# A change to a kernel

A Trainium2 kernel in Tile. Each change is traced through the code before it is run; then its result is given, and at the end why.

## The inputs

From the reference program:

~~~python
D_MODEL = 2048
BATCH = 1
SEQ = 256
DEPTH = 2
GRID_W = 64
N_MIXERS = 2
HEAD_DIM = 128
A_HEADS = 16
A_KV_HEADS = 4
ROPE_THETA = 10000.0
A_Q_BLOCK = 128
A_QKV_WIDTH = (A_HEADS + 2 * A_KV_HEADS) * HEAD_DIM
B_GROUPS = ((128, 1), (512, 4), (2048, 16))
B_HEADS_PER_GROUP = 8
B_Q_BLOCK = 64
B_WIDTH = len(B_GROUPS) * B_HEADS_PER_GROUP * HEAD_DIM
B_QKV_WIDTH = 3 * B_WIDTH
REL_BUCKETS = 32
REL_MAX_DISTANCE = 1024
D_FF = 5632
CONV_WIDTH = 3
EPS = 1e-6
NEG_INF = -1e30
N_A_LAYERS = (DEPTH + 1) // 2
N_B_LAYERS = DEPTH // 2
kernel_name = "hybrid_axial_gqa_dilated_convffn_encoder"
_drawn_inputs = setup_inputs
def setup_inputs(seed: int = 0) -> dict:
    key = jax.random.key(seed)
    ks = jax.random.split(key, 16)
    f32 = jnp.float32
    nrm = lambda k, shape, sc: jax.random.normal(k, shape, f32) * sc
    return {
        "x": jax.random.normal(ks[0], (BATCH, SEQ, D_MODEL), f32),
        "a_w_qkv": nrm(ks[1], (N_A_LAYERS, D_MODEL, A_QKV_WIDTH), D_MODEL ** -0.5),
        "a_w_o": nrm(ks[2], (N_A_LAYERS, A_HEADS * HEAD_DIM, D_MODEL), (A_HEADS * HEAD_DIM) ** -0.5),
        "a_q_gain": 1.0 + nrm(ks[3], (N_A_LAYERS, HEAD_DIM), 0.02),
        "a_k_gain": 1.0 + nrm(ks[4], (N_A_LAYERS, HEAD_DIM), 0.02),
        "b_w_qkv": nrm(ks[5], (N_B_LAYERS, D_MODEL, B_QKV_WIDTH), D_MODEL ** -0.5),
        "b_w_o": nrm(ks[6], (N_B_LAYERS, B_WIDTH, D_MODEL), B_WIDTH ** -0.5),
        "rel_bias": nrm(ks[7], (REL_BUCKETS, len(B_GROUPS) * B_HEADS_PER_GROUP), 0.5),
        "mix_norm": 1.0 + nrm(ks[8], (DEPTH, D_MODEL), 0.02),
        "ffn_norm": 1.0 + nrm(ks[9], (DEPTH, D_MODEL), 0.02),
        "w_up": nrm(ks[10], (DEPTH, D_MODEL, 2 * D_FF), D_MODEL ** -0.5),
        "conv_w": nrm(ks[11], (DEPTH, CONV_WIDTH, 2 * D_FF), CONV_WIDTH ** -0.5),
        "conv_b": nrm(ks[12], (DEPTH, 2 * D_FF), 0.01),
        "w_down": nrm(ks[13], (DEPTH, D_FF, D_MODEL), D_FF ** -0.5),
        "final_norm": 1.0 + nrm(ks[14], (D_MODEL,), 0.02),
    }
def setup_inputs(seed=0):
    import zlib
    import numpy as np
    out = dict(_drawn_inputs(seed))
    spreads = {}
    factors = {'a_q_gain': 8.0,
     'a_k_gain': 8.0,
     'mix_norm': 8.0,
     'conv_b': 5.507,
     'final_norm': 21.625,
     'ffn_norm': 4.929,
     'rel_bias': 3.565}
    for name, (base, spread) in spreads.items():
        noise = np.random.default_rng([zlib.crc32(name.encode()), seed]).standard_normal(out[name].shape)
        drawn = base * np.exp(spread * noise) if base else spread * noise
        out[name] = __import__('jax').numpy.asarray(drawn.astype(out[name].dtype))
    for name, factor in factors.items():
        out[name] = (out[name] * factor).astype(out[name].dtype)
    return out
~~~

## The kernel

This version passes the check below.

~~~python
from contextlib import ExitStack
import concourse.bass as bass
import concourse.tile as tile
from concourse import mybir
from concourse._compat import with_exitstack
F32 = mybir.dt.float32
F32R = mybir.dt.float32r
AF = mybir.ActivationFunctionType
ALU = mybir.AluOpType
AX = mybir.AxisListType
P = 128
D = 2048
NT = 256
NKT = D // P
EPS = 1e-6
NPAIR = 11
NROW = 32 * NPAIR
HALVES = ((0, 6), (6, 11))
SCALE = 128.0 ** -0.5
NRAW, NHL = 4, 4
AHEAD = 60
NWARM = 9
@with_exitstack
def tile_encoder(ctx: ExitStack, tc: tile.TileContext, x, xT, w_a, w_ao, q_gain, k_gain, w_b, w_bo,
                 rel_bias, gains, w_up, conv, w_down, final_norm, rope, ident_c, onehot, out):
    nc = tc.nc
    PS = bass.MemoryType.PSUM
    cpool = ctx.enter_context(tc.tile_pool(name="cpool", bufs=1))
    hpool = ctx.enter_context(tc.tile_pool(name="hpool", bufs=1))
    spool = ctx.enter_context(tc.tile_pool(name="spool", bufs=1))
    small = ctx.enter_context(tc.tile_pool(name="small", bufs=2))
    accp = ctx.enter_context(tc.tile_pool(name="accp", bufs=4, space=PS))
    psp = ctx.enter_context(tc.tile_pool(name="psp", bufs=4, space=PS))
    dpool = ctx.enter_context(tc.tile_pool(name="dpool", bufs=1, space=bass.MemoryType.DRAM))
    ident = cpool.tile([P, P], F32, name="ident")
    gain = cpool.tile([P, 4, NKT], F32, name="gain")
    nhalf = cpool.tile([P, 8], F32, name="nhalf")
    act0 = cpool.tile([P, 8], F32, name="act0")
    nc.gpsimd.memset(nhalf, -0.5)
    ones = cpool.tile([P, P], F32, name="ones")
    nc.gpsimd.memset(ones, 1.0)
    nc.scalar.dma_start(gain, gains)
    nc.scalar.activation(act0, nhalf, AF.Copy)
    nc.gpsimd.dma_start(ident, ident_c)
    h = hpool.tile([P, 2, D], F32, name="h")
    uid = [0]
    def nm(s):
        uid[0] += 1
        return f"{s}_{uid[0]}"
    def ps_tile():
        return psp.tile([P, 512], F32, tag="ps", name=nm("ps"))
    turn = [0]
    def copy(o, i):
        turn[0] ^= 1
        if turn[0]:
            nc.scalar.activation(o, i, AF.Copy)
        else:
            nc.vector.tensor_copy(o, i)
    pending, spare = [], []
    half = [False]
    def start(gen):
        if next(gen, StopIteration) is not StopIteration:
            pending.append(gen)
    def step(mid=False):
        if mid and not half[0]:
            return
        half[0] = False
        while pending:
            at = next(pending[0], StopIteration)
            if at is not StopIteration:
                half[0] = at == "half"
                return
            pending.pop(0)
        if mid:
            return
        if spare and next(spare[0], StopIteration) is StopIteration:
            spare.pop(0)
    def drain(keep=0):
        while len(pending) > keep:
            step()
    def feed_T(acc, lhs, w, n, hh, kgs, first, last):
        raws = []
        for kg in kgs:
            raw = spool.tile([P, 2, 512], F32, tag="raw", name=nm("raw"), bufs=NRAW)
            raws.append(raw.rearrange("p a c -> p (a c)").rearrange("p (k c) -> p k c", c=NT))
            src = w[n, kg].rearrange("p (k c) -> p k c", c=512)[:, :, hh * NT:(hh + 1) * NT]
            nc.sync.dma_start(raws[-1], src)
        for i, kg in enumerate(kgs):
            wh = spool.tile([P, 2, 512], F32R, tag="wh", name=nm("wh"), bufs=NHL)
            wl = spool.tile([P, 2, 512], F32R, tag="wl", name=nm("wl"), bufs=NHL)
            wh, wl = (t.rearrange("p a c -> p (a c)").rearrange("p (k c) -> p k c", c=NT) for t in (wh, wl))
            rk = raws[i]
            with tc.high_priority(offset=AHEAD):
                nc.scalar.activation(wh, rk, AF.Copy)
                nc.vector.tensor_tensor(wl, rk, wh.bitcast(F32), ALU.subtract)
            begin, end = first and i == 0, last and i == len(kgs) - 1
            order = [(kt, j) for kt in range(4) for j in range(2)]
            for n_run, low in enumerate((False, True) if kg % 2 == 0 else (True, False)):
                fin = end and n_run == 1
                for kt, j in sorted(order, key=lambda o: o[1]) if fin else order:
                    c = slice(j * P, (j + 1) * P)
                    st, sp = begin and n_run == 0 and kt == 0, fin and kt == 3
                    if low:
                        nc.tensor.matmul(acc[j][:, :NT], wl[:, kt, c], lhs[4 * kg + kt][0], start=st, stop=sp)
                    else:
                        nc.tensor.matmul(acc[j], wh[:, kt, c], lhs[4 * kg + kt][2], start=st, stop=sp)
            step()
    def half_raw():
        return spool.tile([P, 2, 512], F32, tag="raw", name=nm("raw"), bufs=NRAW)
    def half_hl():
        return [spool.tile([P, 2, 512], F32R, tag=t, name=nm(t), bufs=NHL) for t in ("wh", "wl")]
    def round_raw(hl, r, c):
        nc.scalar.activation(hl[0][:, c], r[:, c], AF.Copy)
        nc.vector.tensor_tensor(hl[1][:, c], r[:, c], hl[0][:, c].bitcast(F32), ALU.subtract)
    def mm_kt(accs, lhs, kg, hls, m, kt, first, last, skewed=False):
        (wh, wl), j = hls[kt // 2], kt % 2
        xh, xl = lhs[4 * kg + kt][:2]
        c = slice(m * P, (m + 1) * P)
        terms = [(xh, wh), (xl, wh), (xh, wl)] if skewed else [(xh, wh), (xh, wl), (xl, wh)]
        for i, (xx, ww) in enumerate(terms):
            nc.tensor.matmul(accs[m], xx[:, c], ww[:, j, :], start=first and kt == 0 and i == 0,
                             stop=last and kt == 3 and i == 2)
    def feed(accs, lhs, kg, wap, first, last, by_m=False):
        raws = [half_raw() for _ in range(2)]
        for i, raw in enumerate(raws):
            nc.sync.dma_start(raw.rearrange("p a c -> p (a c)"), wap[:, i * 1024:(i + 1) * 1024])
        hls = []
        for s in range(2):
            hls.append(half_hl())
            with tc.high_priority(offset=AHEAD):
                round_raw(hls[s], raws[s], slice(0, 2))
            if not by_m:
                for kt in (2 * s, 2 * s + 1):
                    for m in range(2):
                        mm_kt(accs, lhs, kg, hls, m, kt, first, last)
                    step(kt % 2 == 0)
        if by_m:
            for m in range(2):
                for kt in range(4):
                    mm_kt(accs, lhs, kg, hls, m, kt, first, last)
    def feed_first(accs2, lhs, waps, load, prep):
        raws, hls = ([[], []] for _ in range(2))
        for s in range(2):
            for b in range(2):
                raws[b].append(half_raw())
                hls[b].append(half_hl())
        def fetch(b, k0, k1):
            r = raws[b][k0 // 2].rearrange("p a c -> p (a c)")
            o = 512 * (k0 // 2 * 2)
            nc.sync.dma_start(r[:, 512 * k0 - o:512 * k1 - o], waps[b][:, 512 * k0:512 * k1])
        for k0, k1 in ((0, 1), (1, 2), (2, 4)):
            load(k0, k1)
            for b in range(2):
                fetch(b, k0, k1)
        for kt in range(4):
            prep(kt)
            for b in range(2):
                if kt == 2:
                    round_raw(hls[b][1], raws[b][1], slice(0, 2))
                elif kt < 2:
                    round_raw(hls[b][0], raws[b][0], slice(kt, kt + 1))
            for b in range(2):
                for m in range(2):
                    mm_kt(accs2[b], lhs, 0, hls[b], m, kt, True, False, kt < 2 and m == 0)
    def new_acc():
        return [accp.tile([P, 512], F32, tag="acc", name=nm("acc")) for _ in range(2)]
    def project(w, n, lhs, kgs, by_m=False):
        accs = new_acc()
        for i, kg in enumerate(kgs):
            end = i == len(kgs) - 1
            feed(accs, lhs, kg, w[n, kg], i == 0, end, by_m and end)
        return accs
    def project2(w, n0, n1, lhs, kgs, late, first_done, hook=None):
        a0, a1 = new_acc(), new_acc()
        both = ((a0, n0), (a1, n1))
        early = len(kgs) - late
        if hook:
            feed_first((a0, a1), lhs, [w[n, kgs[0]] for n in (n0, n1)], *hook(0, 0))
            order = [(i, b) for i in range(1, early) for b in range(2)]
        else:
            order = [(i, b) for b in range(2) for i in range(early)]
        order += [(i, b) for b in range(2) for i in range(early, len(kgs))]
        for i, b in order:
            if (i, b) == (early, 0):
                drain()
            (accs, n), kg = both[b], kgs[i]
            if hook:
                hook(i, b)
            feed(accs, lhs, kg, w[n, kg], i == 0, i == len(kgs) - 1)
            if b == 0 and i == len(kgs) - 1:
                first_done(a0)
        return a1
    def split(hi, lo, src):
        if lo is None:
            copy(hi, src)
            return
        nc.scalar.activation(hi, src, AF.Copy)
        nc.vector.tensor_tensor(lo, src, hi.bitcast(F32), ALU.subtract)
    def split_scaled(hi, lo, src, sc):
        nc.scalar.activation(hi, src, AF.Copy, scale=sc)
        if lo is None:
            return
        nc.vector.scalar_tensor_tensor(lo, src, sc, hi.bitcast(F32), ALU.mult, ALU.subtract)
    def mm3(o, lhsT, rhs, ls, rs, start, stop):
        (lh, ll), (rh, rl) = lhsT, rhs
        if ll is None:
            nc.tensor.matmul(o, lh[ls], rh[rs], start=start, stop=stop)
            return
        nc.tensor.matmul(o, lh[ls], rh[rs], start=start, stop=False)
        nc.tensor.matmul(o, lh[ls], rl[rs], start=False, stop=False)
        nc.tensor.matmul(o, ll[ls], rh[rs], start=False, stop=stop)
    def pair_tile(pool, shape, tag, bufs=1, whole=False):
        if whole:
            return pool.tile(shape, F32, tag=tag + "h", name=nm(tag), bufs=bufs), None
        return tuple(pool.tile(shape, F32R, tag=tag + c, name=nm(tag + c), bufs=bufs) for c in "hl")
    def new_hT(kt):
        t = hpool.tile([P, 2 * NT], F32R, tag=f"x{kt}", name=nm("xh"))
        return t[:, :NT], t[:, NT:], t
    def new_slot(kt):
        return (hpool.tile([P, NT], F32R, tag=f"ah{kt}", name=nm("ah")),
                hpool.tile([P, NT], F32R, tag=f"al{kt}", name=nm("al")))
    def new_slots(kts):
        return {kt: new_slot(kt) for kt in kts}
    def sumsq_cols(ss, n, junk):
        for m in range(2):
            nc.scalar.activation(junk(), h[:, m, n * 512:(n + 1) * 512], AF.Square,
                                 accum_out=ss[:, m, n:n + 1])
    def block_T(o, s, b, g):
        rows, cols = slice(32 * g, 32 * g + 32), slice(32 * b, 32 * b + 32)
        nc.vector.transpose(o[cols].rearrange("p a (m t) -> p a m t", m=2)[:, :, :, rows],
                            s[rows].rearrange("p m (a c) -> p a m c", c=P)[:, :, :, cols])
    def late_transpose(hT, n, g, pool, tag):
        def put(kt, src):
            hT[kt] = new_hT(kt)
            split_scaled(*hT[kt][:2], src, gain[:, g, kt:kt + 1])
        yield
        if n < 3:
            t = pool.tile([P, 4, NT], F32, tag=tag, name=nm("tT"))
            for b in range(4):
                yield
                for gr in range(4):
                    block_T(t, h[:, :, n * 512:(n + 1) * 512], b, gr)
            yield
            for j in range(4):
                put(4 * n + j, t[:, j, :])
            return
        yield
        for kp in range(2):
            if kp:
                yield
            t = ps_tile()
            for j in range(2):
                kt = 4 * n + 2 * kp + j
                for m in range(2):
                    nc.tensor.transpose(t[:, j * NT + m * P:j * NT + (m + 1) * P],
                                        h[:, m, kt * P:(kt + 1) * P], ident)
            for j in range(2):
                put(4 * n + 2 * kp + j, t[:, j * NT:(j + 1) * NT])
    def rsqrt_mean(dst, ss, n, eps=EPS):
        w = ss.shape[-1]
        ms = small.tile([P, w], F32, tag="ms", name=nm("ms"))
        nc.vector.tensor_scalar(ms, ss, 1.0 / n, eps, op0=ALU.mult, op1=ALU.add)
        nc.gpsimd.tensor_tensor(dst, ms, nhalf[:, :w], ALU.pow)
    warm = spool.tile([P, 2, 512], F32R, tag="wl", name="warm", bufs=NHL)
    nc.vector.memset(warm[:, 0, :].bitcast(F32), 0.0)
    wps = ps_tile()
    for _ in range(NWARM):
        nc.tensor.matmul(wps, warm[:, 0, :P], warm[:, 0, :], start=True, stop=True)
    def finish_rstd(ss):
        tot = small.tile([P, 2], F32, tag="tot", name=nm("tot"))
        nc.vector.tensor_reduce(tot, ss, axis=AX.X, op=ALU.add)
        rstd = small.tile([P, 2], F32, tag="rstd", name=nm("rstd"))
        rsqrt_mean(rstd, tot, D)
        return rstd
    def add_residual(accs, n):
        for m in range(2):
            hs = h[:, m, n * 512:(n + 1) * 512]
            nc.vector.tensor_tensor(hs, accs[m], hs, ALU.add)
    def new_ss():
        return small.tile([P, 2, 4], F32, tag="ss", name=nm("ss"))
    def junk_of(pool):
        return lambda: pool.tile([P, 512], F32, tag="junk", name=nm("junk"))
    def bcast_rstd(rbc, rstd, pool):
        dg = pool.tile([P, 2, P], F32, name=nm("dg"))
        for m in range(2):
            nc.vector.tensor_scalar(dg[:, m, :], ident, rstd[:, m:m + 1], None, op0=ALU.mult)
        yield
        t = ps_tile()
        nc.tensor.matmul(t[:, :NT], ones, dg.rearrange("p m c -> p (m c)"), start=True, stop=True)
        nc.vector.tensor_copy(rbc, t[:, :NT])
    def load_taps(l):
        cr = spool.tile([P, 3, P], F32, tag="cr", name=nm("cr"), bufs=1)
        cw = spool.tile([P, NROW], F32, tag="cw", name=nm("cw"), bufs=1)
        rows = conv[l].rearrange("b o (r c) -> (b o r) c", c=P)
        nc.gpsimd.dma_start(cr[:, 0:2, :], rows[0:2 * P].rearrange("(a p) c -> p a c", p=P))
        nc.gpsimd.dma_start(cr[:NROW - 2 * P, 2, :], rows[2 * P:NROW])
        def turn():
            yield
            t = ps_tile()
            for a in range(3):
                w = min(P, NROW - a * P)
                nc.tensor.transpose(t[:, a * P:a * P + w], cr[:w, a, :], ident[:w, :w])
            nc.vector.tensor_copy(cw, t[:, :NROW])
        return cw, turn()
    def ffn(l, hT, ss_in, cw, g_next, last, side=None):
        with tc.tile_pool(name=nm("fpool"), bufs=1) as fp:
            junk = junk_of(fp)
            rstd = finish_rstd(ss_in)
            part = small.tile([P, 2], F32, tag="part", name=nm("part"), bufs=1)
            hTn, ss = {}, new_ss()
            if last:
                fin = fp.tile([P, D], F32, name="fin")
                nc.gpsimd.dma_start(fin, final_norm.partition_broadcast(P))
            def tap(n, j, i):
                k = 16 * n + 4 * (0, 2, 1, 3)[i] + j
                return cw[:, k:k + 1]
            us = [fp.tile([P, 2, 258], F32, name=nm("u")) for _ in range(3)]
            for u in us:
                nc.gpsimd.memset(u[:, :, P:P + 1], 0.0)
            rbc = fp.tile([P, NT], F32, name=nm("rbc"))
            rb4 = rbc.rearrange("p (m t) -> p m t", m=2)[:, None].to_broadcast([P, 2, 2, P])
            start(bcast_rstd(rbc, rstd, fp))
            def halves(v):
                return v.rearrange("p (m t) -> p m t", m=2)
            def up_post(acc, n, hh, c, after=None):
                u = us.pop(0)
                us.append(u)
                k0 = 2 * hh
                yield
                v = fp.tile([P, 2, NT], F32, tag="v", name=nm("v"), bufs=2)
                for j in range(2):
                    nc.scalar.activation(v[:, j], acc[j][:, NT:], AF.Copy)
                    nc.vector.tensor_tensor(v[:, j], acc[j][:, :NT], v[:, j], ALU.add)
                o = u.rearrange("p j (m t) -> p j m t", m=2)[:, :, :, :P]
                nc.vector.tensor_tensor(o, v.rearrange("p j (m t) -> p j m t", m=2), rb4, ALU.mult)
                for j in range(2):
                    nc.scalar.activation(halves(c[:, j]), halves(u[:, j])[:, :, :P], AF.Identity,
                                         bias=tap(n, k0 + j, 3), scale=tap(n, k0 + j, 1))
                yield
                for j in range(2):
                    cj = halves(c[:, j])
                    nc.vector.scalar_tensor_tensor(cj, halves(u[:, j, :NT])[:, ::-1], tap(n, k0 + j, 0), cj,
                                                   ALU.mult, ALU.add)
                    nc.vector.scalar_tensor_tensor(cj, halves(u[:, j, 1:NT + 1])[:, ::-1], tap(n, k0 + j, 2), cj,
                                                   ALU.mult, ALU.add)
                if after is None:
                    nc.scalar.activation(c, c, AF.Silu)
                else:
                    yield from after()
            def glu(cg, cv, slots, k0):
                nc.gpsimd.tensor_tensor(cv, cg, cv, ALU.mult)
                yield
                for j in range(2):
                    split(*slots[k0 + j], cv[:, j, :])
            kgs = list(range(4))
            for hf, (p0, p1) in enumerate(HALVES):
                slots = {}
                for p in range(p0, p1):
                    slots.update(new_slots(range(4 * (p - p0), 4 * (p - p0) + 4)))
                    for hh in range(2):
                        cg = fp.tile([P, 2, NT], F32, tag="cg", name=nm("cg"), bufs=2)
                        cv = fp.tile([P, 2, NT], F32, tag="cv", name=nm("cv"), bufs=2)
                        def after(cg=cg, cv=cv, slots=slots, k0=4 * (p - p0) + 2 * hh):
                            return glu(cg, cv, slots, k0)
                        ga, va = new_acc(), new_acc()
                        parts = ([0, 1], [2], [3]) if p == 0 and hh == 0 else ([0, 1], [2, 3])
                        if len(parts) == 3:
                            for k, kk in enumerate(parts):
                                if k == 2:
                                    drain()
                                feed_T(ga, hT, w_up[l], p, hh, kk, k == 0, k == 2)
                                if k == 2:
                                    start(up_post(ga, p, hh, cg))
                                feed_T(va, hT, w_up[l], NPAIR + p, hh, kk, k == 0, k == 2)
                        else:
                            for k, kk in enumerate(parts):
                                feed_T(ga, hT, w_up[l], p, hh, kk, k == 0, k == 1)
                            start(up_post(ga, p, hh, cg))
                            for k, kk in enumerate(parts):
                                feed_T(va, hT, w_up[l], NPAIR + p, hh, kk, k == 0, k == 1)
                        start(up_post(va, NPAIR + p, hh, cv, after))
                    if p == 1 and side is not None:
                        spare.append(side())
                def done(accs, n):
                    if hf == 1 and last:
                        for m in range(2):
                            cols = slice(n * 512, (n + 1) * 512)
                            hs = h[:, m, cols]
                            nc.vector.tensor_tensor(hs, accs[m], hs, ALU.add)
                            if n < 3:
                                nc.scalar.activation(junk(), hs, AF.Square, accum_out=ss[:, m, n:n + 1])
                                nc.gpsimd.tensor_tensor(hs, hs, fin[:, cols], ALU.mult)
                            else:
                                nc.vector.scalar_tensor_tensor(junk(), hs, 1.0, hs, ALU.mult, ALU.mult,
                                                               accum_out=ss[:, m, n:n + 1])
                                finish(m)
                        if n == 2:
                            nc.vector.tensor_reduce(part, ss[:, :, :3], axis=AX.X, op=ALU.add)
                            nc.vector.tensor_scalar(part, part, 1.0 / D, EPS, op0=ALU.mult, op1=ALU.add)
                        return
                    add_residual(accs, n)
                    if hf == 1:
                        sumsq_cols(ss, n, junk)
                        start(late_transpose(hTn, n, g_next, fp, "tT"))
                def finish(m):
                    ms = small.tile([P, 1], F32, tag="ms", name=nm("ms"))
                    nc.vector.tensor_scalar(ms, ss[:, m, 3:4], 1.0 / D, part[:, m:m + 1],
                                            op0=ALU.mult, op1=ALU.add)
                    r = small.tile([P, 1], F32, tag="rstd", name=nm("rstd"))
                    nc.gpsimd.tensor_tensor(r, ms, nhalf[:, :1], ALU.pow)
                    for n in (3, 0, 1, 2):
                        hs = h[:, m, n * 512:(n + 1) * 512]
                        if n == 3:
                            nc.vector.scalar_tensor_tensor(hs, hs, r, fin[:, n * 512:(n + 1) * 512],
                                                           ALU.mult, ALU.mult)
                        elif n == 0 or m == 0:
                            nc.scalar.activation(hs, hs, AF.Copy, scale=r)
                        else:
                            nc.vector.tensor_scalar(hs, hs, r, None, op0=ALU.mult)
                        eng = nc.scalar if m == 1 and n % 2 == 0 else nc.sync
                        eng.dma_start(out.rearrange("(p m) c -> m p c", m=2)[m, :, n * 512:(n + 1) * 512], hs)
                np_ = p1 - p0
                drain(1)
                wd = w_down[l][:, p0:p1]
                done(project2(wd, 0, 1, slots, list(range(np_)), 1, lambda a: done(a, 0)), 1)
                for n in (2, 3):
                    done(project(wd, n, slots, list(range(np_)), last and hf == 1 and n == 3), n)
            assert not spare
        return hTn, ss
    def out_proj(w, slots, kgs, late, g_next, junk, pool, tag):
        hTn, ss = {}, new_ss()
        def done(accs, n):
            add_residual(accs, n)
            sumsq_cols(ss, n, junk)
            start(late_transpose(hTn, n, g_next, pool, tag))
        done(project2(w, 0, 1, slots, kgs, late, lambda a: done(a, 0)), 1)
        for n in (2, 3):
            done(project(w, n, slots, kgs), n)
        return hTn, ss
    def evac_scaled(pool, accs, rstd, bufs=2):
        o = pool.tile([P, 2, 512], F32, tag="stg", name=nm("stg"), bufs=bufs)
        for m in range(2):
            nc.scalar.activation(o[:, m, :], accs[m], AF.Copy, scale=rstd[:, m:m + 1])
        return o
    def evac_split(pool, accs, rstd, whole=False):
        hi, lo = pair_tile(pool, [P, 2, 512], "v", 1, whole)
        for m in range(2):
            split_scaled(hi[:, m, :], lo if lo is None else lo[:, m, :], accs[m], rstd[:, m:m + 1])
        return hi, lo
    def heads_T(o, s):
        for hp in range(2):
            if hp:
                yield
            t = ps_tile()
            for j in range(2):
                for m in range(2):
                    i = 2 * hp + j
                    nc.tensor.transpose(t[:, j * NT + m * P:j * NT + (m + 1) * P],
                                        s[:, m, i * P:(i + 1) * P], ident)
            hi, lo = (v[:, 2 * hp:2 * hp + 2, :].rearrange("p a c -> p (a c)") for v in o)
            split(hi, lo, t)
    def heads_T_dve(o, s, pool, tag):
        hi, lo = o
        t = hi if lo is None else pool.tile([P, 4, NT], F32, tag=tag, name=nm("tT"))
        for b in range(4):
            if b:
                yield
            for g in range(4):
                block_T(t, s, b, g)
        if lo is not None:
            split(hi, lo, t)
    def mixer_a():
        with tc.tile_pool(name="apool", bufs=1) as ap:
            junk = junk_of(ap)
            hT, ss_in = {}, new_ss()
            kgs = list(range(4))
            rp = ap.tile([P, 2, 2, P], F32, tag="pTh", name="rp", bufs=2)
            gbs = ap.tile([P, 4, P], F32, tag="pTl", name="gbs", bufs=2)
            tabs = {}
            rstd = []
            def tables():
                nc.sync.dma_start(rp, rope)
                for i, (nme, g) in enumerate((("k", k_gain), ("q", q_gain))):
                    gb = gbs[:, i, :]
                    nc.sync.dma_start(gb, g.partition_broadcast(P))
                    ct = ap.tile([P, 2, P], F32, name="ct_" + nme)
                    st = ap.tile([P, 2, P], F32, name="st_" + nme)
                    gv = gb.rearrange("p (f e c) -> p f e c", f=2, e=2)
                    for m in range(2):
                        nc.gpsimd.tensor_tensor(ct[:, m, :], rp[:, 0, m, :], gb, ALU.mult)
                        so = st[:, m, :].rearrange("p (f e c) -> p f e c", f=2, e=2)
                        si = rp[:, 1, m, :].rearrange("p (f e c) -> p f e c", f=2, e=2)
                        for e in range(2):
                            nc.gpsimd.tensor_tensor(so[:, :, e, :], si[:, :, e, :], gv[:, :, 1 - e, :], ALU.mult)
                    tabs[nme] = (ct, st)
            def load_xT(n):
                xt = ap.tile([P, 4, NT], F32, tag=("qTh", "qTl", "vh", "vl")[n], name=nm("xt"))
                def load(j0, j1):
                    nc.sync.dma_start(xt[:, j0:j1, :], xT[:, 4 * n + j0:4 * n + j1, :])
                def prep(j):
                    kt = 4 * n + j
                    hT[kt] = new_hT(kt)
                    split_scaled(*hT[kt][:2], xt[:, j, :], gain[:, 0, kt:kt + 1])
                if n > 0:
                    load(0, 4)
                    for j in range(4):
                        prep(j)
                return load, prep
            def load_x(n):
                nc.sync.dma_start(h[:, :, n * 512:(n + 1) * 512],
                                  x[:, n * 512:(n + 1) * 512].rearrange("(p m) c -> p m c", m=2))
                sumsq_cols(ss_in, n, junk)
            def hook(i, b):
                if (i, b) == (0, 0):
                    return load_xT(0)
                if (i, b) == (3, 0):
                    load_x(3)
                    rstd.append(finish_rstd(ss_in))
                elif b == 0:
                    load_xT(i)
                    if i == 2:
                        tables()
                elif i < 3:
                    load_x(i - 1)
                    if i == 2:
                        load_xT(3)
                        load_x(2)
            def qk_post(accs, which, keep, scale=1.0):
                s = evac_scaled(ap, accs, rstd[0], 1)
                ct, st = tabs[which]
                ssq = small.tile([P, 8], F32, tag="ssq", name=nm("ssq"))
                r = small.tile([P, 8], F32, tag="rqk", name=nm("rqk"), bufs=3)
                ro = ap.tile([P, 2, 512], F32, tag="ro", name=nm("ro"))
                t2 = ap.tile([P, 2, 512], F32, tag="t2", name=nm("t2"))
                sq = ap.tile([P, 2, 512], F32, tag="sq", name=nm("sq"))
                for m in range(2):
                    nc.scalar.activation(sq[:, m, :], accs[m], AF.Square, scale=rstd[0][:, m:m + 1])
                rv, sv = (t.rearrange("p m (a c) -> p m a c", a=4) for t in (ro, s))
                for m in range(2):
                    t5, s5 = (t[:, m, :].rearrange("p (a f e c) -> p a f e c", a=4, f=2, e=2) for t in (t2, s))
                    st5 = st[:, m, :].rearrange("p (f e c) -> p f e c", f=2, e=2)
                    for e in range(2):
                        nc.gpsimd.tensor_tensor(t5[:, :, :, e, :], s5[:, :, :, 1 - e, :],
                                                st5[:, None, :, e, :].to_broadcast([P, 4, 2, 32]), ALU.mult)
                yield
                nc.vector.tensor_tensor(rv, sv, ct[:, :, None, :].to_broadcast([P, 2, 4, P]), ALU.mult)
                yield
                nc.vector.tensor_tensor(ro, ro, t2, ALU.add)
                nc.vector.tensor_reduce(ssq, sq.rearrange("p m (a c) -> p (m a) c", a=4), axis=AX.X, op=ALU.add)
                rsqrt_mean(r, ssq, P * scale * scale, EPS / (scale * scale))
                keep.extend((ro, r))
            slots = new_slots(range(16))
            kT = pair_tile(ap, [P, 4, NT], "kT")
            def k_gen(accs):
                keep = []
                yield from qk_post(accs, "k", keep)
                ro, rk = keep
                yield
                for m in range(2):
                    kv = ro[:, m, :].rearrange("p (a c) -> p a c", a=4)
                    nc.vector.tensor_tensor(kv, kv, rk[:, 4 * m:4 * m + 4, None].to_broadcast([P, 4, P]),
                                            ALU.mult)
                yield
                yield from heads_T_dve(kT, ro, ap, "sq")
            va = project2(w_a, 4, 5, hT, kgs, 1, lambda a: start(k_gen(a)), hook)
            v = evac_split(ap, va, rstd[0])
            cw, turn = load_taps(0)
            start(turn)
            def attend(g, accs):
                keep = []
                yield from qk_post(accs, "q", keep, SCALE)
                ro, rq = keep
                rqv = rq.rearrange("p (m a) -> p m a", m=2)
                qT = pair_tile(ap, [P, 4, NT], "qT")
                yield
                for _ in heads_T(qT, ro):
                    pass
                prs, pTs, ots = {}, {}, {}
                for k in range(6):
                    yield
                    if k < 4:
                        i = k
                        s = ps_tile()
                        for m in range(2):
                            mm3(s[:, m * NT:(m + 1) * NT], qT, kT,
                                (slice(None), i, slice(m * P, (m + 1) * P)), (slice(None), g), True, True)
                        mx = small.tile([P, 2], F32, tag="mx", name=nm("mx"), bufs=3)
                        nc.vector.tensor_reduce(mx, s.rearrange("p (m c) -> p m c", m=2), axis=AX.X,
                                                op=ALU.max, negate=True)
                        nc.vector.tensor_tensor(mx, mx, rqv[:, :, i], ALU.mult)
                        pr = ap.tile([P, 2, NT], F32, tag="pr", name=nm("pr"), bufs=2)
                        l = small.tile([P, 2], F32, tag="l", name=nm("l"), bufs=3)
                        for m in range(2):
                            nc.scalar.activation(pr[:, m, :], s[:, m * NT:(m + 1) * NT], AF.Exp,
                                                 bias=mx[:, m:m + 1], scale=rq[:, 4 * m + i:4 * m + i + 1],
                                                 accum_out=l[:, m:m + 1])
                        nc.vector.reciprocal(l, l)
                        nc.gpsimd.tensor_tensor(pr, pr, l[:, :, None].to_broadcast([P, 2, NT]), ALU.mult)
                        prs[i] = pr
                    yield "half"
                    if 1 <= k < 5:
                        i = k - 1
                        pr = prs.pop(i)
                        t = ps_tile()
                        for m in range(2):
                            for kt in range(2):
                                nc.tensor.transpose(t[:, kt * NT + m * P:kt * NT + (m + 1) * P],
                                                    pr[:, m, kt * P:(kt + 1) * P], ident)
                        pTs[i] = pair_tile(ap, [P, 2 * NT], "pT", 2)
                        split(pTs[i][0], pTs[i][1], t)
                    if k >= 2:
                        i = k - 2
                        pT = pTs.pop(i)
                        ot = ps_tile()[:, :NT]
                        for kt in range(2):
                            mm3(ot, v, pT, (slice(None), kt, slice(g * P, (g + 1) * P)),
                                (slice(None), slice(kt * NT, (kt + 1) * NT)), kt == 0, kt == 1)
                        hi, lo = slots[4 * g + i]
                        split(hi, lo, ot)
            for g in range(4):
                start(attend(g, project(w_a, g, hT, kgs)))
            return *out_proj(w_ao, slots, kgs, 1, 1, junk, ap, "sq"), cw
    scr0 = dpool.tile([8, P, 512], F32, name="scr0")
    scr1 = dpool.tile([16, P, 256], F32, name="scr1")
    def bias_lines():
        with tc.tile_pool(name="lpool", bufs=1) as lp:
            oh = lp.tile([P, 1024], F32, name="oh")
            nc.gpsimd.dma_start(oh, onehot)
            rb = lp.tile([P, 24], F32, name="rb")
            nc.gpsimd.memset(rb, 0.0)
            nc.gpsimd.memset(rb[32:33, :], -1e30)
            nc.gpsimd.dma_start(rb[:32, :], rel_bias)
            lh = lp.tile([P, 24, 32], F32, name="lh")
            nc.vector.tensor_copy(lh, rb[:, :, None].to_broadcast([P, 24, 32]))
            for b in range(6):
                for _ in range(2):
                    yield
                c0, w = ((0, 512), (512, 256), (768, 256))[b // 2]
                t = ps_tile()
                nc.tensor.matmul(t[:, :w], lh[:, 4 * b:4 * b + 4, :].rearrange("p a r -> p (a r)"),
                                 oh[:, c0:c0 + w], start=True, stop=True)
                ln = lp.tile([P, 512], F32, tag="ln", name=nm("ln"), bufs=2)
                nc.vector.tensor_copy(ln[:, :w], t[:, :w])
                dst = scr0[4 * b:4 * b + 4] if b < 2 else scr1[4 * (b - 2):4 * (b - 2) + 4]
                for i in range(4):
                    yield
                    nc.gpsimd.dma_start(dst[:, 32 * i:32 * i + 32, :], ln[:, :w])
    def mixer_b(hT, ss_in):
        with tc.tile_pool(name="bpool", bufs=1) as bp:
            junk = junk_of(bp)
            rstd = finish_rstd(ss_in)
            slots = {}
            kgs = list(range(4))
            bt0 = bp.tile([P, 4, 2, NT], F32, name="bt0")
            btg = [bp.tile([P, 4, P], F32, name=f"btg{g}") for g in range(2)]
            def biases(hf, g):
                if g == 0:
                    for m in range(2):
                        for b in range(2):
                            rho, sig = divmod(255 + b - m, 2)
                            src = bass.AP(tensor=scr0.tensor,
                                          offset=scr0.offset + 4 * hf * P * 512 + sig * 256 + rho,
                                          ap=[[511, P], [P * 512, 4], [1, P]])
                            nc.gpsimd.dma_start(bt0[:, :, m, b * P:(b + 1) * P], src)
                    return [bt0[:, i] for i in range(4)]
                bt = btg[g - 1]
                src = bass.AP(tensor=scr1.tensor,
                              offset=scr1.offset + ((g - 1) * 8 + 4 * hf) * P * 256 + 127,
                              ap=[[255, P], [P * 256, 4], [1, P]])
                nc.gpsimd.dma_start(bt, src)
                return [bt[:, i] for i in range(4)]
            cw, turn = load_taps(1)
            allp = slice(None)
            for hf in range(2):
                nmx = small.tile([P, 3, 8], F32, tag="nmx", name=nm("nmx"))
                lsum = small.tile([P, 3, 8], F32, tag="lsum", name=nm("lsum"))
                nmv = nmx.rearrange("p g (m a) -> p g m a", m=2)
                probs = []
                e = small.tile([P, 3, 8], F32, tag="e", name=nm("e"))
                def k_gen(accs, kT):
                    ks = evac_scaled(bp, accs, rstd)
                    yield
                    yield
                    yield from heads_T_dve(kT, ks, bp, "vl")
                def s_gen(g, accs, kT, bts, nmx=nmx, lsum=lsum, nmv=nmv, probs=probs, e=e):
                    qs = evac_scaled(bp, accs, rstd)
                    qT = pair_tile(bp, [P, 4, NT], "qT", 1, g > 0)
                    yield
                    yield
                    yield from heads_T_dve(qT, qs, bp, "vl")
                    W = NT if g == 0 else P
                    for i in range(4):
                        yield
                        s = ps_tile()
                        for m in range(2):
                            ks_ = (allp, i) if g == 0 else (allp, i, slice(m * P, (m + 1) * P))
                            mm3(s[:, m * W:(m + 1) * W], qT, kT, (allp, i, slice(m * P, (m + 1) * P)), ks_,
                                True, True)
                        lg = bp.tile([P, 2, NT], F32, tag="lg", name=nm("lg"), bufs=2)
                        lgv = lg[:, :, :W]
                        b = bts[i] if g == 0 else bts[i][:, None, :].to_broadcast([P, 2, P])
                        nc.vector.scalar_tensor_tensor(lgv, s[:, :2 * W].rearrange("p (m c) -> p m c", m=2),
                                                       SCALE, b, ALU.mult, ALU.add)
                        nc.vector.tensor_reduce(nmv[:, g, :, i], lgv, axis=AX.X, op=ALU.max, negate=True)
                        sl = (2 * g + 1) * 4 + i
                        if g == 0:
                            pr = [hpool.tile([P, NT], F32, tag=f"a{c}{sl}", name=nm("pr")) for c in "hl"]
                        else:
                            pt = hpool.tile([P, NT], F32, tag=f"ah{sl}", name=nm("pr"))
                            pr = [pt[:, :P], pt[:, P:]]
                        for m in range(2):
                            c = 4 * m + i
                            nc.scalar.activation(pr[m], lg[:, m, :W], AF.Exp, bias=nmx[:, g, c:c + 1],
                                                 accum_out=lsum[:, g, c:c + 1])
                        probs.append(pr)
                    if g < 2:
                        return
                    mn = small.tile([P, 8], F32, tag="mn", name=nm("mn"))
                    nc.vector.tensor_tensor(mn, nmx[:, 0, :], nmx[:, 1, :], ALU.min)
                    nc.vector.tensor_tensor(mn, mn, nmx[:, 2, :], ALU.min)
                    nc.vector.tensor_tensor(e, mn[:, None, :].to_broadcast([P, 3, 8]), nmx, ALU.subtract)
                    nc.scalar.activation(e, e, AF.Exp)
                    nc.vector.tensor_tensor(lsum, lsum, e, ALU.mult)
                    nc.vector.tensor_tensor(mn, lsum[:, 0, :], lsum[:, 1, :], ALU.add)
                    nc.vector.tensor_tensor(mn, mn, lsum[:, 2, :], ALU.add)
                    nc.vector.reciprocal(mn, mn)
                    nc.vector.tensor_tensor(e, e, mn[:, None, :].to_broadcast([P, 3, 8]), ALU.mult)
                def v_gen(g, accs, hf=hf, probs=probs, e=e):
                    v = evac_split(bp, accs, rstd, g > 0)
                    pTs = {}
                    yield
                    for k in range(5):
                        yield
                        if k < 4:
                            i = k
                            pr = probs[4 * g + i]
                            t = ps_tile()
                            for m in range(2):
                                c = 4 * m + i
                                nc.vector.tensor_scalar(pr[m], pr[m], e[:, g, c:c + 1], None, op0=ALU.mult)
                                for kt in range(2 if g == 0 else 1):
                                    nc.tensor.transpose(t[:, kt * NT + m * P:kt * NT + (m + 1) * P],
                                                        pr[m][:, kt * P:(kt + 1) * P], ident)
                            pT = pTs[i] = pair_tile(bp, [P, 2 * NT], "pT", 2, g > 0)
                            n = 2 * NT if g == 0 else NT
                            split(pT[0][:, :n], pT[1] if pT[1] is None else pT[1][:, :n], t[:, :n])
                        if k >= 1:
                            i = k - 1
                            j = i % 2
                            pT = pTs.pop(i)
                            if j == 0:
                                o = ps_tile()
                            for kt in range(2):
                                vs = (allp, kt, slice(i * P, (i + 1) * P))
                                if g == 0:
                                    mm3(o[:, j * NT:(j + 1) * NT], v, pT, vs,
                                        (allp, slice(kt * NT, (kt + 1) * NT)), kt == 0, kt == 1)
                                else:
                                    mm3(o[:, j * NT + kt * P:j * NT + (kt + 1) * P], v, pT, vs,
                                        (allp, slice(kt * P, (kt + 1) * P)), True, True)
                            sl = (2 * g + hf) * 4 + i
                            slots[sl] = new_slot(sl)
                            hi, lo = slots[sl]
                            split(hi, lo, o[:, j * NT:(j + 1) * NT])
                for g in range(3):
                    bts = biases(hf, g)
                    ka = project(w_b, 6 * g + 2 + hf, hT, kgs)
                    kT = pair_tile(bp, [P, 4, NT], "kT", 1, g > 0)
                    start(k_gen(ka, kT))
                    start(s_gen(g, project(w_b, 6 * g + hf, hT, kgs), kT, bts))
                if hf == 0:
                    start(turn)
                for g in range(3):
                    start(v_gen(g, project(w_b, 6 * g + 4 + hf, hT, kgs)))
            return *out_proj(w_bo, slots, [0, 2, 4, 1, 3, 5], 3, 3, junk, bp, "vl"), cw
    hT, ss, cw = mixer_a()
    hT, ss = ffn(0, hT, ss, cw, 2, False, bias_lines)
    hT, ss, cw = mixer_b(hT, ss)
    ffn(1, hT, ss, cw, None, True)
def _bucket(rel):
    import numpy as np
    nb, exact = 16, 8
    n = np.abs(rel)
    nf = np.maximum(n, 1).astype(np.float32)
    big = exact + (np.log(nf / np.float32(exact)) / np.float32(np.log(1024 / exact))
                   * np.float32(nb - exact)).astype(np.int32)
    big = np.minimum(big, nb - 1)
    return np.where(rel > 0, nb, 0) + np.where(n < exact, n, big)
def _constants():
    import numpy as np
    t = np.arange(NT)
    inv = (np.float32(10000.0) ** (-np.arange(32, dtype=np.float32) / np.float32(32))).astype(np.float32)
    rope = np.zeros((P, 2, 2, P), np.float32)
    for half, pos in ((0, t // 64), (1, t % 64)):
        ang = pos.astype(np.float32)[:, None] * inv[None, :]
        c, s = np.cos(ang), np.sin(ang)
        b = 64 * half
        for tab, q1, q2 in ((0, c, c), (1, -s, s)):
            rope[:, tab, :, b:b + 64] = np.concatenate([q1, q2], axis=1).reshape(P, 2, 64)
    oh = np.zeros((P, 1024), np.float32)
    pos = np.arange(512)
    rel = pos - 255
    row = np.where(np.abs(rel) <= 64, _bucket(rel), 32)
    oh[row, (pos % 2) * 256 + pos // 2] = 1.0
    pos = np.arange(255)
    rel = 2 * (pos - 127)
    for c, dil in ((512, 4), (768, 16)):
        oh[np.where(rel % dil == 0, _bucket(rel), 32), c + pos] = 1.0
    return rope, np.eye(P, dtype=np.float32), oh
def _pack(w):
    k, n = w.shape
    return w.reshape(k // 512, 4, P, n // 512, 512).transpose(3, 0, 2, 1, 4).reshape(n // 512, k // 512, P, 2048)
def kernel(**inputs):
    import numpy as np
    import concourse.bacc as _bacc
    import concourse.tile as _tile
    from concourse.bass_utils import run_bass_kernel_spmd as _run
    a = {k: np.asarray(v) for k, v in inputs.items()}
    rope, eye, oh = _constants()
    mn, fn = a["mix_norm"], a["ffn_norm"]
    gains = np.stack([mn[0], fn[0], mn[1], fn[1]]).reshape(4, NKT, P).transpose(2, 0, 1)
    conv = np.concatenate([a["conv_w"], a["conv_b"][:, None, :]], axis=1)
    conv = conv[:, [0, 2, 1, 3]].reshape(2, 4, 2 * NPAIR, 512).transpose(0, 2, 1, 3).reshape(2, 2 * NPAIR, 1, 2048)
    ins = [
        ("x", a["x"].reshape(NT, D)),
        ("xT", a["x"].reshape(P, 2, NKT, P).transpose(3, 2, 1, 0).reshape(P, NKT, NT)),
        ("w_a", _pack(a["a_w_qkv"][0])),
        ("w_ao", _pack(a["a_w_o"][0])),
        ("q_gain", a["a_q_gain"][0]),
        ("k_gain", a["a_k_gain"][0]),
        ("w_b", _pack(a["b_w_qkv"][0])),
        ("w_bo", _pack(a["b_w_o"][0])),
        ("rel_bias", a["rel_bias"]),
        ("gains", gains),
        ("w_up", np.stack([_pack(a["w_up"][l]) for l in range(2)])),
        ("conv", conv),
        ("w_down", np.stack([_pack(a["w_down"][l]) for l in range(2)])),
        ("final_norm", a["final_norm"]),
        ("rope", rope),
        ("ident", eye),
        ("onehot", oh),
    ]
    nc = _bacc.Bacc("TRN2", target_bir_lowering=False, num_devices=1)
    arrays, args = {}, []
    for name, v in ins:
        v = np.ascontiguousarray(v)
        arrays[f"in_{name}_dram"] = v
        args.append(nc.dram_tensor(f"in_{name}_dram", v.shape, mybir.dt.from_np(v.dtype), kind="ExternalInput").ap())
    args.append(nc.dram_tensor("out_0_dram", (NT, D), F32, kind="ExternalOutput").ap())
    with _tile.TileContext(nc) as tc:
        tile_encoder(tc, *args)
    r = _run(nc, [arrays], core_ids=[0])
    return r.results[0]["out_0_dram"].reshape(1, NT, D)
~~~

## The check

Each version is built for the chip and then run in the instruction-level simulator with its race detector on. The run must end, and the outputs must be finite and agree with the reference within bounds. A version can fail by a data race, a semaphore race, a deadlock, NaN or inf, wrong values, a read of memory that it has not written, or a refusal by the build. The simulator fills memory that was never written with NaN and refuses most reads of bytes that still belong to an earlier tile. Tile gives a tile its slot at its first write; tiles of one tag take their slots in the order in which the code first writes them, while other ready work may be reordered; a deadlock over slots is found when the kernel is built.

## Change 1, to the kernel above

~~~diff
--- before.py
+++ after.py
@@ -41,7 +41,6 @@
     nc.gpsimd.memset(ones, 1.0)
     nc.scalar.dma_start(gain, gains)
     nc.scalar.activation(act0, nhalf, AF.Copy)
-    nc.gpsimd.dma_start(ident, ident_c)
     h = hpool.tile([P, 2, D], F32, name="h")
     uid = [0]
     def nm(s):
@@ -288,8 +287,9 @@
         t = ps_tile()
         nc.tensor.matmul(t[:, :NT], ones, dg.rearrange("p m c -> p (m c)"), start=True, stop=True)
         nc.vector.tensor_copy(rbc, t[:, :NT])
-    def load_taps(l):
-        cr = spool.tile([P, 3, P], F32, tag="cr", name=nm("cr"), bufs=1)
+    def load_taps(l, pool, tag):
+        cr = pool.tile([P, 4, NT], F32, tag=tag, name=nm("cr")).rearrange("p a c -> p (a c)")[:, :3 * P]
+        cr = cr.rearrange("p (a c) -> p a c", a=3)
         cw = spool.tile([P, NROW], F32, tag="cw", name=nm("cw"), bufs=1)
         rows = conv[l].rearrange("b o (r c) -> (b o r) c", c=P)
         nc.gpsimd.dma_start(cr[:, 0:2, :], rows[0:2 * P].rearrange("(a p) c -> p a c", p=P))
@@ -522,6 +522,8 @@
                         tables()
                 elif i < 3:
                     load_x(i - 1)
+                    if i == 1:
+                        nc.sync.dma_start(ident, ident_c)
                     if i == 2:
                         load_xT(3)
                         load_x(2)
@@ -564,7 +566,7 @@
                 yield from heads_T_dve(kT, ro, ap, "sq")
             va = project2(w_a, 4, 5, hT, kgs, 1, lambda a: start(k_gen(a)), hook)
             v = evac_split(ap, va, rstd[0])
-            cw, turn = load_taps(0)
+            cw, turn = load_taps(0, ap, "qTl")
             start(turn)
             def attend(g, accs):
                 keep = []
@@ -624,21 +626,26 @@
     scr1 = dpool.tile([16, P, 256], F32, name="scr1")
     def bias_lines():
         with tc.tile_pool(name="lpool", bufs=1) as lp:
-            oh = lp.tile([P, 1024], F32, name="oh")
-            nc.gpsimd.dma_start(oh, onehot)
+            oc = lp.tile([P, 1024], F32, name="oc")
+            nc.gpsimd.dma_start(oc, onehot)
+            oh = lp.tile([P, 1024], F32R, name="oh")
             rb = lp.tile([P, 24], F32, name="rb")
             nc.gpsimd.memset(rb, 0.0)
             nc.gpsimd.memset(rb[32:33, :], -1e30)
             nc.gpsimd.dma_start(rb[:32, :], rel_bias)
-            lh = lp.tile([P, 24, 32], F32, name="lh")
-            nc.vector.tensor_copy(lh, rb[:, :, None].to_broadcast([P, 24, 32]))
+            nc.gpsimd.tensor_copy(oh, oc)
+            lh, ll = (lp.tile([P, 24, 32], F32R, name=t) for t in ("lh", "ll"))
+            rbb = rb[:, :, None].to_broadcast([P, 24, 32])
+            nc.gpsimd.tensor_copy(lh, rbb)
+            nc.gpsimd.tensor_tensor(ll, rbb, lh.bitcast(F32), ALU.subtract)
             for b in range(6):
                 for _ in range(2):
                     yield
                 c0, w = ((0, 512), (512, 256), (768, 256))[b // 2]
                 t = ps_tile()
-                nc.tensor.matmul(t[:, :w], lh[:, 4 * b:4 * b + 4, :].rearrange("p a r -> p (a r)"),
-                                 oh[:, c0:c0 + w], start=True, stop=True)
+                for part in (lh, ll):
+                    nc.tensor.matmul(t[:, :w], part[:, 4 * b:4 * b + 4, :].rearrange("p a r -> p (a r)"),
+                                     oh[:, c0:c0 + w], start=part is lh, stop=part is ll)
                 ln = lp.tile([P, 512], F32, tag="ln", name=nm("ln"), bufs=2)
                 nc.vector.tensor_copy(ln[:, :w], t[:, :w])
                 dst = scr0[4 * b:4 * b + 4] if b < 2 else scr1[4 * (b - 2):4 * (b - 2) + 4]
@@ -669,7 +676,7 @@
                               ap=[[255, P], [P * 256, 4], [1, P]])
                 nc.gpsimd.dma_start(bt, src)
                 return [bt[:, i] for i in range(4)]
-            cw, turn = load_taps(1)
+            cw, turn = load_taps(1, bp, "vl")
             allp = slice(None)
             for hf in range(2):
                 nmx = small.tile([P, 3, 8], F32, tag="nmx", name=nm("nmx"))
~~~

### Trace

1. Hunks in order.
 - Head: the Pool-queue load of `ident` goes. `ident` stays in `cpool`, [128,128] F32.
 - `load_taps(l, pool, tag)`: `cr` leaves `spool` tag "cr". It becomes a [P, 4, NT] tile of a caller's tag, viewed as [P, 3, 128]. `cw` is unchanged.
 - `hook`: at (1, 1) an SP DMA loads `ident`.
 - `mixer_a`: `load_taps(0, ap, "qTl")`.
 - `bias_lines`: `onehot` lands in `oc`; GpSimd writes F32R `oh`, `lh` and `ll`; two matmuls per block replace one.
 - `mixer_b`: `load_taps(1, bp, "vl")`.

2. `ident`: is it read before its new load is traced? `project2` in `mixer_a` has four `kgs` and `late` = 1, so `early` = 3. With a hook the order is (1,0), (1,1), (2,0), (2,1), (3,0), (3,1), after `hook(0, 0)`. The load is traced at (1,1), after `load_x(0)`. Readers of `ident` are `heads_T`, `turn`, `late_transpose`, `bcast_rstd` and the P transposes in `attend` and `v_gen`. `feed_first` uses none, and `k_gen` uses `heads_T_dve`, which goes through `nc.vector.transpose`. The first reader is `turn` or `attend`, both started after `project2` returns. The DMA is a tracked write, so each reader waits for it. This closes on `va = project2(...)` preceding `start(turn)`.

3. The view of `cr`: 4·256 = 1024 columns, of which `[:, :3 * P]` keeps 384, and `(a c)` with a=3 gives c=128. Writes are `cr[:, 0:2, :]` and `cr[:96, 2, :]` (NROW = 352, less 256). Reads are `cr[:w, a, :]` with w = 128, 128, 96. Nothing unwritten is read.

4. Tag "qTl" in `ap` (one buffer). First writes in order are: `xt` of `load_xT(1)`, `cr`, then the low half of `qT` in `attend(0)`. The `xt` readers are the `split_scaled` calls in `prep`, traced at hook (1,0). Does `cr` let go before `qT` needs the slot? `pending` is a FIFO, with `step` always advancing `pending[0]`. Its order is `k_gen`, `turn`, `attend(0)`. `start(attend)` runs only to the first yield in `qk_post`, before `qT` is created. So `turn` is traced whole, transposes and `cw` copy, before the `qT` writes. `k_gen` puts its scratch under "sq", not "qTl". The chain runs forward, so no wait closes on itself.

5. `bias_lines` operands. `nc.gpsimd.tensor_copy(oh, oc)` and `nc.gpsimd.tensor_tensor(ll, rbb, lh.bitcast(F32), ALU.subtract)` touch SBUF only; the Trainium skill's PSUM page bars GpSimd from PSUM, and none is used here. All rows of `rb` are written: memset 0, row 32 to -1e30, rows 0 to 31 by DMA. `lh` is written before `ll` reads it, with a tracked dependency between the two Pool instructions. `oh` holds 0 and 1, unaffected by rounding. The two matmuls use `start=part is lh` and `stop=part is ll`, so the group starts once and sums lh + ll. Row 32 gives about -1e30, finite. The widths 512, 256, 256 each fit a 2 KiB bank.

6. Space in `ffn(0)`, bytes per partition. `lpool`: oc 4096 + oh 4096 + rb 96 + lh 3072 + ll 3072 + ln 2·2048 = about 18.5 thousand. `hpool`: h 16384, sixteen x tags 32768, 24 pairs of ah/al 49152, total 98304. `spool`: 49152 + 1408. `fpool`: u 6192, rbc 1024, dg 1024, v, cg and cv 12288, junk 2048, tT 4096, total about 26.7 thousand. With `cpool` and `small` of a few KiB the sum is near 198 thousand, against the usable space of about 208 KiB of the Trainium skill's SBUF page. More than 5 KiB is left, so space closes.

7. Tag "vl" in `bp`. The pool has `bufs=1`, and the other users of "vl" in `mixer_b` are: the scratch `t` of `heads_T_dve(kT, ks, bp, "vl")`, the same in `s_gen`, the low half of `v` in `evac_split` for g = 0, and `late_transpose` through `out_proj`. `cw, turn = load_taps(1, bp, "vl")` runs before the `hf` loop, so its two DMAs make `cr` the first writer of the slot. The slot is freed only after the last reader of `cr`, the three `nc.tensor.transpose` calls in `turn`.

8. When is `turn` traced? In `mixer_b`, `if hf == 0: start(turn)` stands after the whole loop `for g in range(3)` of K and Q projections. Even then `start` only runs `turn` to its first `yield`; the transposes come when it reaches the head of `pending`. The queue at that point is whatever remains of k_gen0, s_gen0, k_gen1, s_gen1, k_gen2, s_gen2, followed by `turn`. FIFO order puts every one of those generators wholly before it.

9. Does k_gen0 really need the slot? For g = 0, `kT = pair_tile(bp, [P, 4, NT], "kT", 1, g > 0)` has `whole` False, so `lo` is a tile. In `heads_T_dve`, `t = hi if lo is None else pool.tile([P, 4, NT], F32, tag=tag, ...)` therefore allocates under "vl". Its first write is `block_T(t, s, 0, 0)`. That write must wait for the single "vl" buffer, held by `cr`, hence for the transposes of `turn`.

10. Could the transposes of `turn` be moved ahead to free it? Their inputs, `cr` and `ident`, are ready, and other ready work may be reordered. Their output is `t = ps_tile()`, tag "ps" of `psp`. Tiles of one tag are first written in code order. s_gen0 takes four "ps" tiles before `turn`, the first written by `mm3(s[...], qT, kT, ...)`. Those matmuls read `kT`, which `split(hi, lo, t)` fills only from the "vl" scratch. So the `ps` tile of `turn` cannot be first written until s_gen0's are.

11. The cycle: the `block_T` write to `t` waits for release of `cr`; `cr` waits for the transposes of `turn`; these wait for the earlier "ps" tiles of s_gen0; those wait for `kT`; `kT` waits for `t`. Four "ps" buffers do not help, since the order of first writes and not the count holds it. In `mixer_a` the same helper escaped because `turn` preceded the next user of its tag; here the next users precede `turn`. The old `spool` tag "cr" had no other user, which is what kept the late `start(turn)` harmless.

12. Weighing. The `ident` move, the "qTl" reuse and the split bias table show no fault. The "vl" reuse holds a one-slot buffer across generators that need it and must run first, independent of schedule. The forecast is a deadlock over slots, found when the kernel is built, in `mixer_b` at the first K transpose.

Verdict before the run: it deadlocks (chance of passing: 3 in 100).

### Result

The version deadlocked.

~~~text
DeadlockException: Deadlock detected!
Tile tT_1713_9388 (needed by I-9389, InstStreamTranspose from kernel.py::229) is waiting for a slot of tag 'vl' of pool 'bpool' (bufs=1); all of that tag's slots are held by cr_1665_9166.
Tile stg_1775_9729 (needed by I-9730, InstActivation from kernel.py::443) is waiting for a slot of tag 'stg' of pool 'bpool' (bufs=2); all of that tag's slots are held by stg_1704_9347, stg_1732_9515.
Tile acc_1808_9913 (needed by I-9923, InstMatmult from kernel.py::120) is waiting for a slot of tag 'acc' of pool 'accp' (bufs=4); all of that tag's slots are held by acc_1735_9521, acc_1736_9522, acc_1776_9732, acc_1777_9733.
Tile wh_1824_10003 (needed by I-10005, InstActivation from kernel.py::112) is waiting for a slot of tag 'wh' of pool 'spool' (bufs=4); all of that tag's slots are held by wh_1812_9919, wh_1814_9935, wh_1818_9959, wh_1820_9979.
Tile raw_1847_10108 (needed by I-10110, InstDMACopy from kernel.py::125) is waiting for a slot of tag 'raw' of pool 'spool' (bufs=4); all of that tag's slots are held by raw_1822_9999, raw_1823_10000, raw_1831_10048, raw_1832_10049.
If the tiles on a line above must be live at the same time, raise bufs= for their tag or give some of them another tag.
  line 857, in kernel: with _tile.TileContext(nc) as tc:
~~~

## Trying a fix

Steps 7 to 11 found this fault: `tT_1713_9388`, needed by I-9389 at line 229, is the K scratch, and `cr_1665_9166` holds the only 'vl' slot. The repair must trace the transposes of `turn` before the first `k_gen`; starting it beside `load_taps(1, bp, "vl")` keeps the shared tag.

~~~diff
--- before.py
+++ after.py
@@ -678,4 +678,5 @@
                 return [bt[:, i] for i in range(4)]
             cw, turn = load_taps(1, bp, "vl")
+            start(turn)
             allp = slice(None)
             for hf in range(2):
@@ -776,6 +777,4 @@
                     start(k_gen(ka, kT))
                     start(s_gen(g, project(w_b, 6 * g + hf, hT, kgs), kT, bts))
-                if hf == 0:
-                    start(turn)
                 for g in range(3):
                     start(v_gen(g, project(w_b, 6 * g + 4 + hf, hT, kgs)))
~~~

`turn` now stands in `pending` behind only the late transposes of `ffn(0)` and ahead of every K and Q generator. Its "ps" tile then precedes those of `s_gen`, so `cr` leaves 'vl' without needing `kT`. The previous `cw` has all its readers traced in `ffn(0)`. No space is added. The remaining risks are an unseen wait on the region of `fpool` and a second fault in the split bias table; both look small. Chance of passing: 90 in 100.

The patched version passed the check.

The run confirms that the build now orders every instruction and that outputs agree, in the simulator only, not on a chip. It tests the other hunks together, none alone. The patch cures the fault and keeps the change whole, giving up the late place of `turn`: "vl" scratch now waits for its transposes. "The repair must trace" is too strong: giving `cr` its own tag again in `mixer_b` would also break the cycle.

## Why change 1 failed

The deciding rule is the one given under the check, that tiles of one tag are first written in code order, with `bufs=1` from the code. It binds twice here, over "vl" and over "ps". In the passing kernel `cr` had its own tag in `spool`, which protected the same late `start(turn)`.

On a chip. The build stops while the instructions are being ordered, so no program exists and nothing reaches a chip.

The trace in hindsight. Steps 8 to 11 decided it, and they hold. Step 4 lists the "qTl" writes only as far as `attend(0)`; the three later `attend` generators also write a low half, after `cr`, so its conclusion stands. Step 6's total is an estimate; the patched version's run shows that the tiles fit, not the total itself. The results settle the doubt over the single "vl" slot, and no second fault showed behind it.

To carry over. When a tile moves from a tag of its own to a shared tag, check that its last reader can run without waiting for the later tile that needs its slot. Follow the generator order and the code order of PSUM tiles: a reader traced after that later tile is a fault only if it waits on it, here through the "ps" tiles of `s_gen`.
